# Duplicating the high half of the queries across partition halves for the split-precision score matmuls

A Trainium2 kernel in raw Bass, reviewed for correctness before it was run.

## The reference

~~~python
import math
import jax, jax.numpy as jnp
from jax import lax
import numpy as np
D_MODEL = 1024
BATCH = 1
SEQ = 512
DEPTH = 2
CHUNK = 64
Q_BLOCK = 128
HEAD_DIM = 64
N_HEADS_DIFF = 4
DIFF_V_DIM = 2 * HEAD_DIM
N_HEADS_SB = 8
N_HEADS_FOX = 8
W_DIFF = N_HEADS_DIFF * DIFF_V_DIM
W_SB = N_HEADS_SB * HEAD_DIM
W_FOX = N_HEADS_FOX * HEAD_DIM
D_MIX = W_DIFF + W_SB + W_FOX
ROT_DIM = HEAD_DIM // 4
ROPE_THETA = 500000.0
NORM_EPS = 1e-6
IN_SPLITS = [W_DIFF, W_DIFF, W_DIFF, W_DIFF,
             W_SB, W_SB, W_SB, W_SB,
             W_FOX, W_FOX, W_FOX, W_FOX,
             N_HEADS_FOX]
D_IN = sum(IN_SPLITS)
def rms_norm(x, gain):
    xf = x.astype(jnp.float32)
    y = xf * lax.rsqrt(jnp.mean(xf * xf, axis=-1, keepdims=True) + NORM_EPS)
    return (y * gain.astype(jnp.float32)).astype(x.dtype)
def rope_tables(seq):
    pos = jnp.arange(seq, dtype=jnp.float32)
    inv_freq = ROPE_THETA ** (-jnp.arange(0, ROT_DIM, 2, dtype=jnp.float32) / ROT_DIM)
    ang = pos[:, None] * inv_freq[None, :]
    return jnp.cos(ang), jnp.sin(ang)
def apply_partial_rope(t, cos, sin):
    rot, rest = t[..., :ROT_DIM], t[..., ROT_DIM:]
    r1, r2 = rot[..., :ROT_DIM // 2], rot[..., ROT_DIM // 2:]
    rot = jnp.concatenate([r1 * cos - r2 * sin, r2 * cos + r1 * sin], axis=-1).astype(t.dtype)
    return jnp.concatenate([rot, rest], axis=-1)
def diff_attention(q, k, v, lam, lambda_init, sub_gain):
    seq = q.shape[3]
    scale = q.shape[-1] ** -0.5
    chunk_id = jnp.arange(seq) // CHUNK
    outs = []
    for i in range(seq // Q_BLOCK):
        q0, q1 = i * Q_BLOCK, (i + 1) * Q_BLOCK
        s = jnp.einsum('bhcqd,bhckd->bhcqk', q[:, :, :, q0:q1], k[:, :, :, :q1]).astype(jnp.float32) * scale
        allowed = chunk_id[:q1][None, :] <= chunk_id[q0:q1][:, None]
        p = jax.nn.softmax(jnp.where(allowed, s, -jnp.inf), axis=-1)
        w = p[:, :, 0] - lam * p[:, :, 1]
        outs.append(jnp.einsum('bhqk,bhkd->bhqd', w, v[:, :, :q1].astype(jnp.float32)))
    o = jnp.concatenate(outs, axis=2)
    return rms_norm(o, sub_gain) * (1.0 - lambda_init)
def stick_breaking_attention(q, k, v):
    seq = q.shape[2]
    scale = q.shape[-1] ** -0.5
    pos = jnp.arange(seq)
    outs = []
    for i in range(seq // Q_BLOCK):
        q0, q1 = i * Q_BLOCK, (i + 1) * Q_BLOCK
        z = jnp.einsum('bhqd,bhkd->bhqk', q[:, :, q0:q1], k[:, :, :q1]).astype(jnp.float32) * scale
        strict = pos[:q1][None, :] < pos[q0:q1][:, None]
        log_keep = jnp.where(strict, jax.nn.log_sigmoid(-z), 0.0)
        log_rest = lax.cumsum(log_keep, axis=3, reverse=True) - log_keep
        a = jnp.where(strict, jnp.exp(jax.nn.log_sigmoid(z) + log_rest), 0.0)
        outs.append(jnp.einsum('bhqk,bhkd->bhqd', a, v[:, :, :q1].astype(jnp.float32)))
    return jnp.concatenate(outs, axis=2)
def forgetting_attention(q, k, v, cum_log_f):
    seq = q.shape[2]
    scale = q.shape[-1] ** -0.5
    pos = jnp.arange(seq)
    outs = []
    for i in range(seq // Q_BLOCK):
        q0, q1 = i * Q_BLOCK, (i + 1) * Q_BLOCK
        logits = jnp.einsum('bhqd,bhkd->bhqk', q[:, :, q0:q1], k[:, :, :q1]).astype(jnp.float32) * scale
        logits = logits + cum_log_f[:, :, q0:q1, None] - cum_log_f[:, :, None, :q1]
        causal = pos[:q1][None, :] <= pos[q0:q1][:, None]
        p = jax.nn.softmax(jnp.where(causal, logits, -jnp.inf), axis=-1)
        outs.append(jnp.einsum('bhqk,bhkd->bhqd', p, v[:, :, :q1].astype(jnp.float32)))
    return jnp.concatenate(outs, axis=2)
def hybrid_layer(x, w_in, f_bias, lam_vec, subln, w_out, g_pre, g_post, layer_idx, cos, sin):
    b, s, _ = x.shape
    dt = x.dtype
    h = rms_norm(x, g_pre)
    p = h @ w_in
    split_at = np.cumsum(IN_SPLITS)[:-1].tolist()
    qa, ka, va, ga, qs, ks, vs, gs, qf, kf, vf, gf, ff = jnp.split(p, split_at, axis=-1)
    def heads(t, n, d):
        return t.reshape(b, s, n, d).transpose(0, 2, 1, 3)
    def merge(t):
        return t.transpose(0, 2, 1, 3).reshape(b, s, -1).astype(dt)
    qa = apply_partial_rope(qa.reshape(b, s, N_HEADS_DIFF, 2, HEAD_DIM).transpose(0, 2, 3, 1, 4), cos, sin)
    ka = apply_partial_rope(ka.reshape(b, s, N_HEADS_DIFF, 2, HEAD_DIM).transpose(0, 2, 3, 1, 4), cos, sin)
    lambda_init = 0.8 - 0.6 * math.exp(-0.3 * layer_idx)
    lv = lam_vec.astype(jnp.float32)
    lam = jnp.exp(jnp.sum(lv[0] * lv[1])) - jnp.exp(jnp.sum(lv[2] * lv[3])) + lambda_init
    ya = merge(diff_attention(qa, ka, heads(va, N_HEADS_DIFF, DIFF_V_DIM), lam, lambda_init, subln))
    ya = ya * jax.nn.silu(ga)
    yb = merge(stick_breaking_attention(heads(qs, N_HEADS_SB, HEAD_DIM), heads(ks, N_HEADS_SB, HEAD_DIM),
                                        heads(vs, N_HEADS_SB, HEAD_DIM)))
    yb = yb * jax.nn.silu(gs)
    log_f = jax.nn.log_sigmoid((ff + f_bias).astype(jnp.float32)).transpose(0, 2, 1)
    cum_log_f = jnp.cumsum(log_f, axis=-1)
    yc = merge(forgetting_attention(heads(qf, N_HEADS_FOX, HEAD_DIM), heads(kf, N_HEADS_FOX, HEAD_DIM),
                                    heads(vf, N_HEADS_FOX, HEAD_DIM), cum_log_f))
    yc = yc * jax.nn.silu(gf)
    y = jnp.concatenate([ya, yb, yc], axis=-1) @ w_out
    return x + rms_norm(y, g_post)
def first_inputs(seed: int = 0) -> dict:
    key = jax.random.key(seed)
    ks = jax.random.split(key, 8)
    x = jax.random.normal(ks[0], (BATCH, SEQ, D_MODEL), jnp.float32)
    w_in = jax.random.normal(ks[1], (DEPTH, D_MODEL, D_IN), jnp.float32) * D_MODEL ** -0.5
    forget_bias = jax.random.uniform(ks[2], (DEPTH, N_HEADS_FOX), jnp.float32, minval=1.0, maxval=4.0)
    diff_lambda = 0.1 * jax.random.normal(ks[3], (DEPTH, 4, HEAD_DIM), jnp.float32)
    diff_subln = 1.0 + 0.02 * jax.random.normal(ks[4], (DEPTH, DIFF_V_DIM), jnp.float32)
    w_out = jax.random.normal(ks[5], (DEPTH, D_MIX, D_MODEL), jnp.float32) * D_MIX ** -0.5
    pre_norm = 1.0 + 0.02 * jax.random.normal(ks[6], (DEPTH, D_MODEL), jnp.float32)
    post_norm = 1.0 + 0.02 * jax.random.normal(ks[7], (DEPTH, D_MODEL), jnp.float32)
    return {"x": x, "w_in": w_in, "forget_bias": forget_bias, "diff_lambda": diff_lambda,
            "diff_subln": diff_subln, "w_out": w_out, "pre_norm": pre_norm, "post_norm": post_norm}
def first_block(x, w_in, forget_bias, diff_lambda, diff_subln, w_out, pre_norm, post_norm):
    cos, sin = rope_tables(x.shape[1])
    for l in range(DEPTH):
        x = hybrid_layer(x, w_in[l], forget_bias[l], diff_lambda[l], diff_subln[l], w_out[l],
                         pre_norm[l], post_norm[l], l, cos, sin)
    return x
DEPTH_2 = 1
D_RNN = 1024
N_LRU_BLOCKS = 16
LRU_BLOCK = D_RNN // N_LRU_BLOCKS
CONV_WIDTH = 4
LRU_C = 8.0
ATTN_GROUPS = ((128, 1), (512, 4), (2048, 16))
N_GROUPS = len(ATTN_GROUPS)
HEADS_PER_GROUP = 4
HEAD_DIM_2 = 128
ATTN_WIDTH = N_GROUPS * HEADS_PER_GROUP * HEAD_DIM_2
ATTN_OUT_WIDTH = HEADS_PER_GROUP * HEAD_DIM_2
ROPE_DIM = HEAD_DIM_2 // 4
N_BRANCHES = 2
D_FF = ((8 * D_MODEL // 3 + 255) // 256) * 256
IN_WIDTH = 2 * D_RNN + 3 * ATTN_WIDTH + N_BRANCHES * D_MODEL
EPS = 1e-6
NEG = -1e30
def rms_norm_2(x, g):
    xf = x.astype(jnp.float32)
    y = xf * lax.rsqrt(jnp.mean(xf * xf, axis=-1, keepdims=True) + EPS)
    return (y * g.astype(jnp.float32)).astype(x.dtype)
def causal_depthwise_conv(x, w, b):
    y = lax.conv_general_dilated(
        x, w[:, None, :].astype(x.dtype), window_strides=(1,),
        padding=((CONV_WIDTH - 1, 0),), dimension_numbers=('NWC', 'WIO', 'NWC'),
        feature_group_count=x.shape[-1])
    return y + b.astype(x.dtype)
def rg_lru(x, w_rg, b_rg, w_ig, b_ig, lam):
    B, S, _ = x.shape
    xf = x.astype(jnp.float32)
    xb = xf.reshape(B, S, N_LRU_BLOCKS, LRU_BLOCK)
    r = jax.nn.sigmoid(jnp.einsum('bsnc,ncd->bsnd', xb, w_rg.astype(jnp.float32)).reshape(B, S, D_RNN) + b_rg.astype(jnp.float32))
    i = jax.nn.sigmoid(jnp.einsum('bsnc,ncd->bsnd', xb, w_ig.astype(jnp.float32)).reshape(B, S, D_RNN) + b_ig.astype(jnp.float32))
    log_a = -LRU_C * r * jax.nn.softplus(-lam.astype(jnp.float32))
    a = jnp.exp(log_a)
    mult = jnp.sqrt(-jnp.expm1(2.0 * log_a))
    mult = jnp.where(jnp.arange(S)[None, :, None] == 0, 1.0, mult)
    u = mult * (i * xf)
    def combine(left, right):
        a1, b1 = left
        a2, b2 = right
        return a1 * a2, a2 * b1 + b2
    _, h = lax.associative_scan(combine, (a, u), axis=1)
    return h.astype(x.dtype)
def partial_rope(t, cos, sin):
    half = ROPE_DIM // 2
    t1 = t[..., :half]
    t2 = t[..., half:ROPE_DIM]
    return jnp.concatenate([t1 * cos - t2 * sin, t2 * cos + t1 * sin, t[..., ROPE_DIM:]], axis=-1)
def dilated_window_attention(q, k, v, window, dilation):
    B, S, H, Dh = q.shape
    w_sub = window // dilation
    L = -(-S // dilation)
    nb = -(-L // Q_BLOCK)
    Lp = nb * Q_BLOCK
    pad = Lp * dilation - S
    def to_blocks(t):
        t = jnp.pad(t.astype(jnp.float32), ((0, 0), (0, pad), (0, 0), (0, 0)))
        t = t.reshape(B, Lp, dilation, H, Dh).transpose(0, 2, 1, 3, 4)
        return t.reshape(B, dilation, nb, Q_BLOCK, H, Dh)
    def with_prev(t):
        prev = jnp.pad(t[:, :, :-1], ((0, 0), (0, 0), (1, 0), (0, 0), (0, 0), (0, 0)))
        return jnp.concatenate([prev, t], axis=3)
    qb = to_blocks(q)
    kb = with_prev(to_blocks(k))
    vb = with_prev(to_blocks(v))
    qi = jnp.arange(Q_BLOCK)[:, None]
    kj = jnp.arange(2 * Q_BLOCK)[None, :]
    diff = qi + Q_BLOCK - kj
    band = (diff >= 0) & (diff <= w_sub)
    has_prev = (jnp.arange(nb)[:, None, None] > 0) | (kj[None] >= Q_BLOCK)
    mask = band[None] & has_prev
    s = jnp.einsum('brnqhc,brnkhc->brnhqk', qb, kb)
    s = jnp.where(mask[None, None, :, None], s, NEG)
    m = jnp.max(s, axis=-1, keepdims=True)
    p = jnp.exp(s - m)
    den = jnp.sum(p, axis=-1, keepdims=True)
    o = jnp.einsum('brnhqk,brnkhc->brnqhc', p, vb) / jnp.swapaxes(den, 3, 4)
    lse = jnp.swapaxes((m + jnp.log(den))[..., 0], 3, 4)
    o = o.reshape(B, dilation, Lp, H, Dh).transpose(0, 2, 1, 3, 4).reshape(B, Lp * dilation, H, Dh)[:, :S]
    lse = lse.reshape(B, dilation, Lp, H).transpose(0, 2, 1, 3).reshape(B, Lp * dilation, H)[:, :S]
    return o, lse
def second_inputs(seed: int = 0) -> dict:
    key = jax.random.key(seed)
    ks = jax.random.split(key, 24)
    f32 = jnp.float32
    def nrm(k, shape, fan_in):
        return jax.random.normal(k, shape, f32) * (fan_in ** -0.5)
    def gain(k):
        return 1.0 + 0.02 * jax.random.normal(k, (DEPTH_2, D_MODEL), f32)
    x = jax.random.normal(ks[0], (BATCH, SEQ, D_MODEL), f32)
    offset = jax.random.randint(ks[1], (BATCH, 1), 0, 4096, dtype=jnp.int32)
    positions = offset + jnp.arange(SEQ, dtype=jnp.int32)[None, :]
    u = jax.random.uniform(ks[2], (DEPTH_2, D_RNN), f32, 0.9, 0.999)
    a_base = u ** (1.0 / LRU_C)
    lru_lambda = jnp.log(a_base) - jnp.log1p(-a_base)
    return {
        "x": x,
        "positions": positions,
        "pre_mix_norm": gain(ks[3]),
        "w_in": nrm(ks[4], (DEPTH_2, D_MODEL, IN_WIDTH), D_MODEL),
        "conv_w": nrm(ks[5], (DEPTH_2, CONV_WIDTH, D_RNN), CONV_WIDTH),
        "conv_b": 0.01 * jax.random.normal(ks[6], (DEPTH_2, D_RNN), f32),
        "w_rg": nrm(ks[7], (DEPTH_2, N_LRU_BLOCKS, LRU_BLOCK, LRU_BLOCK), LRU_BLOCK),
        "b_rg": 0.01 * jax.random.normal(ks[8], (DEPTH_2, D_RNN), f32),
        "w_ig": nrm(ks[9], (DEPTH_2, N_LRU_BLOCKS, LRU_BLOCK, LRU_BLOCK), LRU_BLOCK),
        "b_ig": 0.01 * jax.random.normal(ks[10], (DEPTH_2, D_RNN), f32),
        "lru_lambda": lru_lambda,
        "w_lru_proj": nrm(ks[11], (DEPTH_2, D_RNN, D_MODEL), D_RNN),
        "w_attn_proj": nrm(ks[12], (DEPTH_2, ATTN_OUT_WIDTH, D_MODEL), ATTN_OUT_WIDTH),
        "w_out": nrm(ks[13], (DEPTH_2, D_MODEL, D_MODEL), D_MODEL),
        "post_mix_norm": gain(ks[14]),
        "pre_ffn_norm": gain(ks[15]),
        "w_ffn_gate": nrm(ks[16], (DEPTH_2, D_MODEL, D_FF), D_MODEL),
        "w_ffn_up": nrm(ks[17], (DEPTH_2, D_MODEL, D_FF), D_MODEL),
        "w_ffn_down": nrm(ks[18], (DEPTH_2, D_FF, D_MODEL), D_FF),
        "post_ffn_norm": gain(ks[19]),
    }
def second_block(x, positions, pre_mix_norm, w_in, conv_w, conv_b, w_rg, b_rg, w_ig, b_ig,
              lru_lambda, w_lru_proj, w_attn_proj, w_out, post_mix_norm, pre_ffn_norm,
              w_ffn_gate, w_ffn_up, w_ffn_down, post_ffn_norm):
    B, S, _ = x.shape
    dt = x.dtype
    inv_freq = ROPE_THETA ** (-jnp.arange(0, ROPE_DIM, 2, dtype=jnp.float32) / ROPE_DIM)
    ang = positions.astype(jnp.float32)[..., None] * inv_freq
    cos = jnp.cos(ang)[:, :, None, :].astype(dt)
    sin = jnp.sin(ang)[:, :, None, :].astype(dt)
    split_at = np.cumsum([D_RNN, D_RNN, ATTN_WIDTH, ATTN_WIDTH, ATTN_WIDTH]).tolist()
    for l in range(DEPTH_2):
        h = rms_norm_2(x, pre_mix_norm[l])
        proj = h @ w_in[l].astype(dt)
        xr, gr, q, k, v, gates = jnp.split(proj, split_at, axis=-1)
        xr = causal_depthwise_conv(xr, conv_w[l], conv_b[l])
        xr = rg_lru(xr, w_rg[l], b_rg[l], w_ig[l], b_ig[l], lru_lambda[l])
        y_lru = (xr * jax.nn.gelu(gr)) @ w_lru_proj[l].astype(dt)
        q = q.reshape(B, S, N_GROUPS, HEADS_PER_GROUP, HEAD_DIM_2)
        k = k.reshape(B, S, N_GROUPS, HEADS_PER_GROUP, HEAD_DIM_2)
        v = v.reshape(B, S, N_GROUPS, HEADS_PER_GROUP, HEAD_DIM_2)
        q = partial_rope(q, cos[:, :, None], sin[:, :, None]) * (HEAD_DIM_2 ** -0.5)
        k = partial_rope(k, cos[:, :, None], sin[:, :, None])
        outs, lses = [], []
        for g, (window, dilation) in enumerate(ATTN_GROUPS):
            o_g, lse_g = dilated_window_attention(q[:, :, g], k[:, :, g], v[:, :, g], window, dilation)
            outs.append(o_g)
            lses.append(lse_g)
        o = jnp.stack(outs, axis=2)
        wts = jax.nn.softmax(jnp.stack(lses, axis=2), axis=2)
        o = jnp.sum(wts[..., None] * o, axis=2).reshape(B, S, ATTN_OUT_WIDTH).astype(dt)
        y_attn = o @ w_attn_proj[l].astype(dt)
        g_lru, g_attn = jnp.split(jax.nn.sigmoid(gates), N_BRANCHES, axis=-1)
        mix = (g_lru * y_lru + g_attn * y_attn) @ w_out[l].astype(dt)
        x = x + rms_norm_2(mix, post_mix_norm[l])
        h = rms_norm_2(x, pre_ffn_norm[l])
        f = (jax.nn.silu(h @ w_ffn_gate[l].astype(dt)) * (h @ w_ffn_up[l].astype(dt))) @ w_ffn_down[l].astype(dt)
        x = x + rms_norm_2(f, post_ffn_norm[l])
    return x
def setup_inputs(seed=0):
    out = dict(first_inputs(seed))
    for name, value in second_inputs(seed + 1).items():
        if name != "x":
            out[name + "_2"] = value
    return out
def reference(
    x, w_in, forget_bias, diff_lambda, diff_subln, w_out, pre_norm, post_norm, positions_2,
    pre_mix_norm_2, w_in_2, conv_w_2, conv_b_2, w_rg_2, b_rg_2, w_ig_2, b_ig_2, lru_lambda_2,
    w_lru_proj_2, w_attn_proj_2, w_out_2, post_mix_norm_2, pre_ffn_norm_2, w_ffn_gate_2,
    w_ffn_up_2, w_ffn_down_2, post_ffn_norm_2,
):
    x = first_block(
        x, w_in, forget_bias, diff_lambda, diff_subln, w_out, pre_norm, post_norm,
    )
    return second_block(
        x, positions_2, pre_mix_norm_2, w_in_2, conv_w_2, conv_b_2, w_rg_2, b_rg_2, w_ig_2,
        b_ig_2, lru_lambda_2, w_lru_proj_2, w_attn_proj_2, w_out_2, post_mix_norm_2,
        pre_ffn_norm_2, w_ffn_gate_2, w_ffn_up_2, w_ffn_down_2, post_ffn_norm_2,
    )
_drawn_inputs = setup_inputs
def setup_inputs(seed=0):
    import zlib
    import numpy as np
    out = dict(_drawn_inputs(seed))
    spreads = {}
    factors = {'diff_subln': 2.907,
     'pre_mix_norm_2': 3.445,
     'b_rg_2': 38.574,
     'b_ig_2': 27.355,
     'post_mix_norm_2': 5.13,
     'pre_ffn_norm_2': 12.353,
     'post_ffn_norm_2': 55.121,
     'conv_b_2': 4.478}
    for name, (base, spread) in spreads.items():
        noise = np.random.default_rng([zlib.crc32(name.encode()), seed]).standard_normal(out[name].shape)
        drawn = base * np.exp(spread * noise) if base else spread * noise
        out[name] = __import__('jax').numpy.asarray(drawn.astype(out[name].dtype))
    for name, factor in factors.items():
        out[name] = (out[name] * factor).astype(out[name].dtype)
    return out
~~~

## The kernel before

This version passed the check below.

Parts that the change does not touch are left out, as marked.

~~~python
import math
import numpy as np
import concourse.bass as bass
from concourse import mybir
S, D, P = 512, 1024, 128
TT, DC = S // P, D // P
DEPTH, HD = 2, 64
KINDS = ("diff", "sb", "fox")
ROT1, ROT2 = 16, 32
H2, G2 = 4, 3
D_FF = 2816
FC = D_FF // P
NEG = -1e30
EPS = 1e-6
BC = 2
COLS = 512
RING = 4
LAM_INIT = [0.8 - 0.6 * math.exp(-0.3 * l) for l in range(DEPTH)]
HEADS_AT = {"diff": (10, 13, 16, 18), "sb": (11, 13, 16, 18), "fox": (12, 14, 16, 18), "dil": (8, 13, 17, 18)}
ATT_STEPS = 19
NORM_CHUNKS = (range(DC // 2), range(DC // 2, DC))
LRU_EARLY = 7
S0, S1, BT, BO = 4, 5, 6, 7
MASKS = ("causal", "strict", "chunk", "prev", "mod4d", "mod4", "mod16d", "mod16")
def plan():
    groups, steps, blocks = [], [], []
    def dense(tag, rows, orient, **more):
        g = dict(tag=tag, n=rows // BC, orient=orient, index=len(groups), first=len(blocks), **more)
        groups.append(g)
# ... lines 30 to 138 left out
    for st in steps:
# ... lines 140 to 160 left out
        elif st[0] == "att":
# ... lines 162 to 189 left out
            if n in HEADS_AT[kind] and part == 1:
                p = HEADS_AT[kind].index(n)
                take(("Y", l, kind, p), BT)
                mark("y_high", (l, kind, p))
# ... lines 194 to 199 left out
STEPS, GROUPS, BLOCKS, USE, MARKS = plan()
NB = len(BLOCKS)
def build(nc, x, wstream, w_ff, f_bias, lam_vec, subln, gains, post_gains, masks, ident_in, sel_in, rope1, positions,
          inv_freq, conv_w, conv_b, w_gates, b_gates, lru_lambda, x_spill, out):
    f32, f32r, bf16, i32 = mybir.dt.float32, mybir.dt.float32r, mybir.dt.bfloat16, mybir.dt.int32
    ALU, ACT, AX = mybir.AluOpType, mybir.ActivationFunctionType, mybir.AxisListType
# ... lines 206 to 212 left out
    x_res = at("x_res", [P, TT, D], f32)
    vhl = at("vhl", [P, TT, 8, 2, HD], f32r, cursor[0] - TT * D * 4)
    mix = x_res[:, :, :].rearrange("p t (a s) -> p (t a) s", s=S)
    act_at = cursor[0]
# ... lines 217 to 236 left out
    gate = at("gate", [P, 4, S], f32)
    q_dup = at("q_dup", [P, 4, 2, S], f32r)
    q_low = at("q_low", [P, 4, 2, S], f32r)
    k_hl = at("k_hl", [P, 4, 2, S], f32r)
# ... lines 241 to 244 left out
    wff_hl = at("wff_hl", [P, 2, DC, 8], f32r)
    lv = at("lv", [P, DEPTH, 4, HD], f32)
    lru_am = at("lru_am", [P, DC, 2, S], f32, arena)
    lru_hl = at("lru_hl", [P, DC, 2, S], f32r, arena)
    PAD = 4
# ... lines 250 to 252 left out
    q2 = at("q2", [P, G2 * H2, S], f32, over)
    k2 = at("k2", [P, G2 * H2, S], f32, over + 24576)
    v2 = at("v2", [P, TT, G2 * H2 * P], f32, over + 49152)
    hid_hl = at("hid_hl", [P, FC, 2, S], f32r, arena)
    cursor[0] = max(cursor[0], arena + FC * 2 * S * 4)
    mask_b = at("mask_b", [P, len(MASKS) + 1, P], bf16)
    ident = at("ident", [P, P], f32)
    sel = at("sel", [P, 8], f32)
    y_sq = at("y_sq", [P, P], f32)
    ones = at("ones", [P, 1], f32)
    zero = at("zero", [P, 1], f32)
    eps = at("eps", [P, 1], f32)
    g_pre = at("g_pre", [P, 4, DC], f32)
    g_post = at("g_post", [P, D], f32)
    fb = at("fb", [8, DEPTH], f32)
    sub_g = at("sub_g", [P, DEPTH], f32)
    rope_1 = at("rope_1", [P, 2, TT, ROT1 // 2], f32)
    rope_2 = at("rope_2", [P, 2, TT, ROT2 // 2], f32)
    ang = at("ang", [P, TT, ROT2 // 2], f32)
    red = at("red", [P, 2, TT, ROT2 // 2], f32)
    turns = at("turns", [P, 2, TT, ROT2 // 2], f32)
    posi = at("posi", [P, TT], i32)
    posf = at("posf", [P, TT], f32)
    invf = at("invf", [P, ROT2 // 2], f32)
    cw = at("cw", [P, DC, 4], f32)
    cb = at("cb", [P, DC], f32)
    wg = probs[:, 0:4, :].rearrange("p a (b n) -> p (a b) n", n=P)
    bg = at("bg", [P, 2, DC], f32)
    lam8 = at("lam8", [P, 3, DC], f32)
    stat = at("stat", [P, 64], f32)
    sums = at("sums", [P, 2, 4], f32)
    nmax = at("nmax", [P, 2, 4], f32)
    rinv = at("rinv", [P, 4, 2], f32)
    lam = at("lam", [P, 8], f32)
    bank = [nc.alloc_psum_tensor(f"bank{i}", [P, S], f32) for i in range(8)]
    s_high_done = nc.alloc_semaphore("high_done")
    s_low_done = nc.alloc_semaphore("low_done")
    s_block_used = nc.alloc_semaphore("block_used")
    s_consts = nc.alloc_semaphore("consts")
    s_first = nc.alloc_semaphore("first")
    s_dve_step = nc.alloc_semaphore("dve_step")
    s_act_step = nc.alloc_semaphore("act_step")
    s_rows_max = nc.alloc_semaphore("rows_max")
    s_sticks = nc.alloc_semaphore("sticks")
    s_qk_high = nc.alloc_semaphore("qk_high")
    s_v_high = nc.alloc_semaphore("v_high")
    s_p_high = nc.alloc_semaphore("p_high")
    s_soft = nc.alloc_semaphore("soft")
    s_pv_done = nc.alloc_semaphore("pv_done")
    s_rms = nc.alloc_semaphore("rms")
    s_y_high = nc.alloc_semaphore("y_high")
    s_y_low = nc.alloc_semaphore("y_low")
    x_in = [nc.alloc_semaphore(f"x_in{t}") for t in range(TT)]
    s_x_new = nc.alloc_semaphore("x_new")
    s_h_scale = nc.alloc_semaphore("h_scale")
    s_h_rows = nc.alloc_semaphore("h_rows")
    s_norm_high = nc.alloc_semaphore("norm_high")
    s_gain_in = nc.alloc_semaphore("gain_in")
    s_roped = nc.alloc_semaphore("roped")
    s_ff_split = nc.alloc_semaphore("ff_split")
    s_ff_log = nc.alloc_semaphore("ff_log")
    s_ck_ready = nc.alloc_semaphore("ck_ready")
    s_lam_dots = nc.alloc_semaphore("lam_dots")
    s_lam_exp = nc.alloc_semaphore("lam_exp")
    s_spilled = nc.alloc_semaphore("spilled")
    s_wg_in = nc.alloc_semaphore("wg_in")
    s_conv_done = nc.alloc_semaphore("conv_done")
    s_ix_done = nc.alloc_semaphore("ix_done")
    s_exp_done = nc.alloc_semaphore("exp_done")
    s_am_done = nc.alloc_semaphore("am_done")
    s_mult_done = nc.alloc_semaphore("mult_done")
    s_lru_val = nc.alloc_semaphore("lru_val")
    s_lru_high = nc.alloc_semaphore("lru_high")
    s_lru_low = nc.alloc_semaphore("lru_low")
    s_lam_log = nc.alloc_semaphore("lam_log")
    s_lam8_ready = nc.alloc_semaphore("lam8_ready")
    s_ang_ready = nc.alloc_semaphore("ang_ready")
    s_sin_done = nc.alloc_semaphore("sin_done")
    s_mix_high = nc.alloc_semaphore("mix_high")
    s_mix_low = nc.alloc_semaphore("mix_low")
    s_hid_val = nc.alloc_semaphore("hid_val")
    s_hid_high = nc.alloc_semaphore("hid_high")
    s_hid_low = nc.alloc_semaphore("hid_low")
    s_x_back = nc.alloc_semaphore("x_back")
    s_stored = nc.alloc_semaphore("stored")
    s_y_scale = nc.alloc_semaphore("y_scale")
    s_setup = nc.alloc_semaphore("setup")
    loaded = [nc.alloc_semaphore(f"loaded{i}") for i in range(RING)]
    bank_full = [nc.alloc_semaphore(f"bank_full{i}") for i in range(8)]
    bank_free = [nc.alloc_semaphore(f"bank_free{i}") for i in range(8)]
    def full(key):
# ... lines 344 to 360 left out
    def group_drained(g):
        return [drained(("dense", g["index"], j)) for j in range(4)]
    def group_turned(g):
        return [drained(("rope", g["index"], j)) for j in range(4)]
    def geometry(kind, a, i):
        first = max(i - 1, 0) if kind == "dil" and a == 0 else 0
# ... lines 367 to 370 left out
                return "causal" if kb == i else "prev"
            return ("mod4", "mod16")[a - 1] + ("d" if kb == i else "")
        return {"diff": "chunk", "sb": "strict", "fox": "causal"}[kind] if kb == i else None
    def p_slot(kind, n, a):
        return (n % 2) * (3 if kind == "dil" else 2) + a
    def operand(g):
        if g["tag"] == "o" or (g["tag"] == "mix" and g["which"] == 1):
            return y_hl
        if g["tag"] == "mix":
            return lru_hl
        return hid_hl if g["tag"] == "down" else act_hl
    LAST = [group("o", l=l, ki=len(KINDS) - 1, m=1)["index"] for l in range(DEPTH)]
    LAST += [group("o2", m=1)["index"], group("down", m=1)["index"]]
    AFTER_NORM = {("qk", 0, 0, 0): 0, ("qk", 1, 0, 0): 1, ("xr", 0, 0, 0): 2, ("ffn", 0, 0, 0): 3}
    def values_before(gi):
        n = 0
        for st in STEPS:
            if st == ("drain", gi):
                return n
            if st[0] == "att" and 0 <= st[3] - 2 < 16 and st[4] == 0:
                n += len(value_maps(st[2]))
    def prev_kind(l, kind):
        order = [(i, k) for i in range(DEPTH) for k in KINDS]
        return order[order.index((l, kind)) - 1]
    def norm_blocks(i):
        n = 0
        for st in STEPS:
            if st[:2] == ("norm", i):
                return n
            n += st[0] == "block" and st[4][-1] == 3
    def o_end(l, kind):
        order = [(i, k) for i in range(DEPTH) for k in KINDS] + [(2, "dil")]
        pl, pk = order[order.index((l, kind)) - 1]
        g = group("o", l=pl, kind=pk, m=1)
        return g["first"] + g["n"]
    def ready(pe, l, kind, m=0):
        if kind == "dil":
            for g in range(G2):
                for done_tile in group_turned(group("q2", g=g)):
                    pe.wait_ge(*done_tile)
                for done_tile in group_turned(group("k2", g=g)):
                    pe.wait_ge(*done_tile)
            return
        for done_tile in (group_turned if kind == "diff" else group_drained)(group("qk", l=l, kind=kind, m=m)):
            pe.wait_ge(*done_tile)
        if kind == "fox":
            pe.wait_ge(s_ck_ready, l + 1)
    def values_ready(pe, l, kind):
        for v in ([group("v2", g=g) for g in range(G2)] if kind == "dil" else [group("v", l=l, kind=kind)]):
            for done_tile in group_drained(v):
                pe.wait_ge(*done_tile)
    FIRST = [(ident, ident_in), (g_pre, gains)]
    CONSTS = [(mask_b, masks), (sel, sel_in), (wff, w_ff),
              (fb, f_bias), (lv, lam_vec), (sub_g, subln), (rope_1, rope1), (posi, positions),
              (invf, inv_freq), (cw, conv_w), (cb, conv_b), (bg, b_gates), (lam8[:, 0], lru_lambda)]
    def whole(t):
        return t if isinstance(t, bass.AP) else t[tuple(slice(None) for _ in t.shape)]
    with nc.Block() as block:
        @block.sync
        def _(sp):
            for t in range(TT):
                sp.dma_start(x_res[:, t, :], x.rearrange("b (t p) d -> p (b t) d", p=P)[:, t, :]).then_inc(x_in[t], 16)
                if t == 0:
                    for dst, src in FIRST:
                        sp.dma_start(whole(dst), whole(src)).then_inc(s_first, 16)
            for b in range(RING):
                if b == 2:
                    for dst, src in CONSTS:
                        sp.dma_start(whole(dst), whole(src)).then_inc(s_consts, 16)
                sp.dma_start(w_raw[:, b, :], wstream[b]).then_inc(loaded[b], 16)
            with sp.Fori(1, NB // RING) as turn:
                for slot in range(RING):
                    sp.wait_ge(s_block_used, turn * RING + slot - RING + 1)
                    sp.dma_start(w_raw[:, slot, :], wstream[bass.ds(turn * RING + slot, 1)].rearrange("a p n -> (a p) n"))\
                        .then_inc(loaded[slot], 16)
            for b in range(NB // RING * RING, NB):
                sp.wait_ge(s_block_used, b - RING + 1)
                sp.dma_start(w_raw[:, b % RING, :], wstream[b]).then_inc(loaded[b % RING], 16)
            for t in range(TT):
                sp.wait_ge(s_x_new, 3 * TT + t + 1)
                sp.dma_start(out.rearrange("b (t p) d -> p (b t) d", p=P)[:, t, :], x_res[:, t, :]).then_inc(s_stored, 16)
            sp.wait_ge(s_stored, 16 * TT)
        @block.gpsimd
        def _(pool):
            def low(b, slot):
                pool.wait_ge(s_high_done, b + 1)
                nc.gpsimd.tensor_tensor(
                    w_hl[:, slot, 1].rearrange("p c n -> p (c n)"), w_raw[:, slot, :],
                    w_hl[:, slot, 0].rearrange("p c n -> p (c n)").bitcast(f32),
                    ALU.subtract).then_inc(s_low_done, 1)
            with pool.Fori(0, NB // RING) as turn:
# ... lines 462 to 466 left out
        def _(pe):
# ... lines 468 to 476 left out
            def product(b, gi, k, tiles):
                g = GROUPS[gi]
                A, w = operand(g), w_hl[:, b % RING]
                if tiles[0] == 0:
                    last = (k + 1) * BC
                    if g["tag"] == "o":
                        pe.wait_ge(s_y_low, MARKS["y_low", (g["l"], g["kind"], last - 1)])
                    if g["tag"] == "mix":
                        if g["which"] == 0:
# ... lines 486 to 533 left out
            def rope_turn(gi, nth):
                pe.wait_ge(s_roped, nth)
                if nth == 1:
                    pe.wait_ge(s_first, 16 * len(FIRST))
                for j in range(4):
                    if earlier(("rope", gi, j))[1] > 0:
# ... lines 540 to 544 left out
            def scores(l, kind, n):
                p, i = n // 4, n % 4
                for a in unit_maps(kind):
# ... lines 548 to 550 left out
                    to = bank_of(("S", l, kind, n, a))
                    rows, keys = slice(i * P, (i + 1) * P), slice(first * P, (first + nb) * P)
                    if kind == "dil":
                        pe.matmul(to[:, 0:nb * P], q2[:, a * H2 + p, rows], k2[:, a * H2 + p, keys], start=True, stop=False)
                    else:
                        pe.matmul(to[:, 0:nb * P], q_dup[:, p, a, rows], k_hl[:, p, a, keys], start=True, stop=False)
                        pe.matmul(to[:, 0:nb * P], q_low[:, p, a, rows], k_hl[:, p, a, keys], start=False, stop=False)
                    if kind == "fox":
# ... lines 559 to 619 left out
            for st in STEPS:
# ... lines 621 to 626 left out
                elif st[0] == "ropeturn":
                    ropes += 1
                    rope_turn(st[1], ropes)
                    if ropes == 1:
                        pe.wait_ge(s_consts, 16 * len(CONSTS))
                elif st[:2] == ("lru", "decide"):
                    gates(st[2])
                elif st[0] == "att":
# ... lines 635 to 648 left out
                    else:
# ... lines 650 to 652 left out
                        if n in HEADS_AT[kind]:
                            heads_turn(l, kind, HEADS_AT[kind].index(n))
        @block.scalar
        def _(act):
            step = [0]
            def link(ins):
                step[0] += 1
                ins.then_inc(s_act_step, 1)
                act.wait_ge(s_act_step, step[0])
            def high(b):
# ... lines 663 to 665 left out
                nc.scalar.activation(w_hl[:, b % RING, 0].rearrange("p c n -> p (c n)"), w_raw[:, b % RING, :],
                                     ACT.Copy).then_inc(s_high_done, 1)
            def row_scale(src, t, at_, first=None):
                lo = 0 if first is None else D // 2
                link(nc.scalar.activation(probs[:, 0:2, :].rearrange("p a s -> p (a s)")[:, lo:D], src[:, t, lo:D],
                                          ACT.Square, accum_out=stat[:, at_ + t:at_ + t + 1]))
                link(nc.scalar.activation(stat[:, at_ + 4 + t:at_ + 5 + t], stat[:, at_ + t:at_ + t + 1], ACT.Ln,
                                          bias=eps[:, 0:1] if first is None else first, scale=1.0 / D))
                return nc.scalar.activation(stat[:, at_ + 8 + t:at_ + 9 + t], stat[:, at_ + 4 + t:at_ + 5 + t],
                                            ACT.Exp, scale=-0.5)
            def norm_row(i, t):
                if i == 0:
# ... lines 678 to 681 left out
            def norm(i):
                if i == 0:
                    act.preload_act_table_set("natural_log_exp_and_others")
                    act.wait_ge(s_setup, 1)
                    for t in range(TT):
                        norm_row(0, t)
                    act.wait_ge(s_first, 16 * len(FIRST))
                act.dma_start(g_post[:, :], post_gains[i:i + 1, :].partition_broadcast(P)).then_inc(s_gain_in, 16)
                if i > 0:
                    act.wait_ge(s_block_used, norm_blocks(i))
            def norm_high(i, part):
                for c in NORM_CHUNKS[part]:
                    act.wait_ge(*full(("norm", i, c)))
                    nc.scalar.activation(act_hl[:, c, 0, :], bank_of(("norm", i, c))[:, :], ACT.Copy,
                                         scale=g_pre[:, i, c:c + 1]).then_inc(s_norm_high, 1)
            def forget(l):
                act.wait_ge(*drained(("ff", l)))
                link(nc.scalar.activation(ff_log, ff_in, ACT.Abs))
                link(nc.scalar.activation(ff_log, ff_log, ACT.Exp, scale=-1.0))
                nc.scalar.activation(ff_log, ff_log, ACT.Ln, bias=ones[0:8, 0:1]).then_inc(s_ff_log, 1)
                act.wait_ge(s_lam_dots, l + 1)
                nc.scalar.activation(lam[:, 2:4], lam[:, 0:2], ACT.Exp).then_inc(s_lam_exp, 1)
            def drain(gi):
# ... lines 705 to 712 left out
                if tag in ("qk", "q2", "k2") and g["orient"] == "tok":
                    before = [x["index"] for x in GROUPS[:gi] if x["orient"] == "tok" and x["tag"] in ("qk", "q2", "k2")]
                    if before:
                        act.wait_ge(*full(("rope", before[-1], 3)))
                if tag == "g" and (g["l"], g["ki"]) != (0, 0):
                    act.wait_ge(s_y_low, MARKS["y_low", prev_kind(g["l"], g["kind"]) + (3,)])
                for j in range(4):
                    act.wait_ge(*tile_full(gi, j))
                    ps = bank[j]
                    done = freed(("dense", gi, j))
                    if tag in ("qk", "q2", "k2") and g["orient"] == "tok":
                        nc.scalar.activation(tok_tmp[:, j, :], ps[:, :], ACT.Copy).then_inc(done, 1)
                    elif tag == "qk":
                        qk_high(g, j, ps)
                    elif tag == "v" and g["kind"] != "diff":
                        nc.scalar.activation(vhl[:, j, :, 1, :], ps[:, :].rearrange("p (h d) -> p h d", d=HD), ACT.Copy)\
                            .then_inc(s_v_high, 1)
                    elif tag == "v":
                        nc.scalar.activation(vv[:, j, :], ps[:, :], ACT.Copy).then_inc(done, 1)
                    elif tag == "v2":
                        nc.scalar.activation(v2[:, j, g["g"] * COLS:(g["g"] + 1) * COLS], ps[:, :], ACT.Copy).then_inc(done, 1)
                    elif tag == "g":
                        nc.scalar.activation(gate[:, j, :], ps[:, :], ACT.Silu).then_inc(done, 1)
                    elif tag == "xr":
                        nc.scalar.activation(xpad[:, 4 * g["m"] + j, PAD:], ps[:, :], ACT.Copy).then_inc(done, 1)
                    elif tag == "gr":
                        nc.scalar.activation(gelu[:, 4 * g["m"] + j, :], ps[:, :], ACT.Gelu_apprx_tanh).then_inc(done, 1)
                    elif tag == "gate" and g["which"] == 0:
                        if j == 0:
                            act.wait_ge(s_spilled, 32)
                        nc.scalar.activation(mix[:, 4 * g["m"] + j, :], ps[:, :], ACT.Sigmoid).then_inc(done, 1)
                    elif tag == "gate":
                        if j == 0:
                            act.wait_ge(s_pv_done, values_before(gi))
                        nc.scalar.activation(sig[:, 4 * g["m"] + j, :], ps[:, :], ACT.Sigmoid).then_inc(done, 1)
                    elif tag == "ffn" and j < 2:
                        n = 2 * g["m"] + j
                        if n - 1 > 0:
                            act.wait_ge(s_hid_val, n - 1)
                        nc.scalar.activation(probs[:, j, :], ps[:, :], ACT.Silu).then_inc(done, 1)
                    elif tag == "ffn":
                        n = 2 * g["m"] + j - 2
                        act.wait_ge(s_hid_val, n + 1)
                        nc.scalar.activation(hid_hl[:, n, 0, :], probs[:, j, :], ACT.Copy).then_inc(s_hid_high, 1)
                if tag == "g":
                    act.preload_act_table_set("sigmoid_and_others" if g["kind"] == "sb" else "natural_log_exp_and_others")
            def qk_high(g, j, ps):
                p, heads_ = 2 * g["m"] + j // 2, (slice(0, HD), slice(HD, P))
                if j % 2 == 0:
                    if (g["l"], g["ki"]) != (0, 0):
                        act.wait_ge(*full(("S",) + prev_kind(g["l"], g["kind"]) + (4 * p + 3, 1)))
                    for a in range(2):
                        for rows in heads_:
                            ins = nc.scalar.activation(q_dup[rows, p, a, :], ps[heads_[a], :], ACT.Copy, scale=HD ** -0.5)
                else:
                    for a in range(2):
                        ins = nc.scalar.activation(k_hl[heads_[a], p, a, :], ps[heads_[a], :], ACT.Copy)
                ins.then_inc(s_qk_high, 1)
            def rope(gi):
                g = GROUPS[gi]
                for j in range(4):
                    act.wait_ge(*full(("rope", gi, j)))
                    ps = bank_of(("rope", gi, j))
                    if g["tag"] == "qk":
                        qk_high(g, j, ps)
                        continue
                    scale = {"q2": (2 * HD) ** -0.5}.get(g["tag"], 1.0)
                    dst = {"q2": q2, "k2": k2}[g["tag"]]
                    nc.scalar.activation(dst[:, g["g"] * H2 + j, :], ps[:, :], ACT.Copy, scale=scale)\
                        .then_inc(freed(("rope", gi, j)), 1)
            def soften(l, kind, n):
                par = n % 2
                if n >= 2:
                    act.wait_ge(*full(("T", l, kind, n - 2, value_maps(kind)[-1])))
                for a in unit_maps(kind):
                    _, nb = geometry(kind, a, n % 4)
                    row = probs[:, p_slot(kind, n, a), 0:nb * P]
                    ps = bank_of(("S", l, kind, n, a))[:, 0:nb * P]
                    if kind == "sb":
                        act.wait_ge(*full(("S", l, kind, n, a)))
                        nc.scalar.activation(row, ps, ACT.Sigmoid)
                        nc.scalar.activation(ps, ps, ACT.Sigmoid, scale=-1.0).then_inc(s_sticks, 1)
                        continue
                    if kind != "dil" or a == 0:
                        act.wait_ge(s_rows_max, MARKS["rows_max", (l, kind, n, a)])
                    b = 0 if kind == "dil" else a
                    in_bank = kind == "diff" and a == 1
                    nc.scalar.activation(ps if in_bank else row, ps, ACT.Exp, bias=nmax[:, par, b:b + 1],
                                         accum_out=sums[:, par, a:a + 1])\
                        .then_inc(s_soft if in_bank else freed(("S", l, kind, n, a)), 1)
            def turned(l, kind, n, a):
                _, nb = geometry(kind, a, n % 4)
                m = USE["map", l, kind, n, a]
                act.wait_ge(*full(("T", l, kind, n, a)))
                if m > 2:
                    act.wait_ge(s_pv_done, m - 2)
                ps = bank_of(("T", l, kind, n, a))[:, 0:nb * P]
                if kind in ("sb", "fox"):
                    nc.scalar.activation(pt_hl[:, m % 3, 0, 0:nb * P], ps, ACT.Copy).then_inc(s_p_high, 1)
                    return
                nc.scalar.activation(probs_t[:, m % 3, 0:nb * P], ps, ACT.Copy).then_inc(freed(("T", l, kind, n, a)), 1)
            def row_rms(l, n):
                act.wait_ge(s_pv_done, USE["map", l, "diff", n, 0] + 1)
                link(nc.scalar.activation(y_sq[:, :], bank[BO][:, 0:P], ACT.Square, accum_out=stat[:, 16:17]))
                link(nc.scalar.activation(stat[:, 17:18], stat[:, 16:17], ACT.Ln, bias=eps[:, 0:1], scale=1.0 / P))
                nc.scalar.activation(stat[:, 18 + n % 2:19 + n % 2], stat[:, 17:18], ACT.Exp, scale=-0.5)\
                    .then_inc(s_rms, 1)
            def heads(l, kind, p):
# ... lines 821 to 824 left out
                else:
                    act.wait_ge(*drained(("Y", l, kind, p)))
                    src = y_tmp[:, :]
                if p == 0 and (l, kind) != (0, KINDS[0]):
                    act.wait_ge(s_block_used, o_end(l, kind))
                nc.scalar.activation(y_hl[:, p, 0, :], src, ACT.Copy).then_inc(s_y_high, 1)
            def lru(part, c):
                if part == "decide":
                    if c == 0:
                        link(nc.scalar.activation(lam8[:, 1], lam8[:, 0], ACT.Abs))
                        link(nc.scalar.activation(lam8[:, 1], lam8[:, 1], ACT.Exp, scale=-1.0))
                        nc.scalar.activation(lam8[:, 1], lam8[:, 1], ACT.Ln, bias=ones[:, 0:1]).then_inc(s_lam_log, 1)
                    act.wait_ge(*full(("r", c)))
# ... lines 838 to 844 left out
                elif part == "decay":
                    act.wait_ge(*drained(("r", c)))
                    if c == 0:
                        act.wait_ge(s_lam8_ready, 1)
                    nc.scalar.activation(lru_am[:, c, 1, :], xpad[:, c, PAD:], ACT.Tanh, scale=lam8[:, 2, c:c + 1])
                    nc.scalar.activation(lru_am[:, c, 0, :], xpad[:, c, PAD:], ACT.Exp, scale=lam8[:, 2, c:c + 1])\
                        .then_inc(s_exp_done, 1)
                elif part == "scale":
                    act.wait_ge(s_am_done, c + 1)
                    nc.scalar.activation(lru_am[:, c, 1, :], lru_am[:, c, 1, :], ACT.Sqrt, scale=-1.0)\
                        .then_inc(s_mult_done, 1)
                else:
                    act.wait_ge(s_lru_val, c + 1)
                    nc.scalar.activation(lru_hl[:, c, 0, :], gelu[:, c, :], ACT.Copy).then_inc(s_lru_high, 1)
            def first_half(i):
                y = y_ffn if i == 3 else y_acc
# ... lines 861 to 863 left out
                for t in range(TT):
                    act.wait_ge(*drained(("dense", LAST[i] - 1, t)))
                    link(nc.scalar.activation(probs[:, 0, :], y[:, t, 0:D // 2], ACT.Square,
                                              accum_out=stat[:, 40 + t:41 + t]))
                link(nc.scalar.activation(stat[:, 44:48], stat[:, 40:44], ACT.Identity, bias=eps[:, 0:1], scale=1.0 / D))
            def post(i):
                y = y_ffn if i == 3 else y_acc
# ... lines 871 to 879 left out
            for st in STEPS:
# ... lines 881 to 883 left out
                elif st[0] == "drain":
                    drain(st[1])
                    if st[1] + 1 in LAST:
                        first_half(LAST.index(st[1] + 1))
                elif st[0] == "norm":
                    norm(st[1])
# ... lines 890 to 931 left out
                elif st[0] == "mixsplit":
                    for c in range(4 * st[1], 4 * st[1] + 4):
                        act.wait_ge(*drained(("dense", group("mix", m=st[1], which=1)["index"], c % 4)))
                        nc.scalar.activation(act_hl[:, c, 0, :], mix[:, c, :], ACT.Copy).then_inc(s_mix_high, 1)
                elif st[0] == "post":
                    post(st[1])
        @block.vector
        def _(dve):
            step = [0]
            def link(ins):
                step[0] += 1
                ins.then_inc(s_dve_step, 1)
                dve.wait_ge(s_dve_step, step[0])
            def setup():
# ... lines 946 to 951 left out
            def setup_constants():
                dve.wait_ge(s_consts, 16 * len(CONSTS))
                link(nc.vector.tensor_copy(sel_r[:, :], sel[:, :]))
                for l in range(DEPTH):
# ... lines 956 to 962 left out
            def norm(i):
                if i == 0:
                    dve.wait_ge(s_first, 16 * len(FIRST))
                    for t in range(TT):
                        norm_row(0, t)
# ... lines 968 to 998 left out
            def drain(gi, tiles=range(4)):
# ... lines 1000 to 1005 left out
                if tag == "v" and g["kind"] != "diff":
                    for j in range(4):
                        dve.wait_ge(s_v_high, MARKS["v_high", (gi, j)])
                        nc.vector.tensor_tensor(vhl[:, j, :, 0, :], bank[j][:, :].rearrange("p (h d) -> p h d", d=HD),
                                                vhl[:, j, :, 1, :].bitcast(f32), ALU.subtract)\
# ... lines 1011 to 1014 left out
                for j in tiles:
# ... lines 1016 to 1020 left out
                    if tag == "o":
# ... lines 1022 to 1024 left out
                        else:
                            dve.wait_ge(*drained(("dense", group("o", l=g["l"], ki=g["ki"] - 1, m=g["m"])["index"], j)))
                            nc.vector.tensor_tensor(dst, ps[:, :], dst, ALU.add).then_inc(done, 1)
                    elif tag == "o2":
# ... lines 1029 to 1052 left out
            def qk_low(g, j, key):
                p, heads_ = 2 * g["m"] + j // 2, (slice(0, HD), slice(HD, P))
                dve.wait_ge(s_qk_high, MARKS["qk_high", (g["index"], j)])
                ps = bank_of(key)
                for a, rows in enumerate(heads_):
# ... lines 1058 to 1061 left out
                    else:
                        ins = nc.vector.tensor_tensor(k_hl[heads_[1 - a], p, a, :], ps[rows, :],
                                                      k_hl[rows, p, a, :].bitcast(f32), ALU.subtract)
                ins.then_inc(freed(key), 1)
            def rope_low(gi):
                if GROUPS[gi]["tag"] == "qk":
# ... lines 1068 to 1090 left out
            def stick(l, kind, n, a):
# ... lines 1092 to 1094 left out
                back = ps[:, 0:nb * P][:, ::-1]
                dve.wait_ge(s_sticks, MARKS["sticks", (l, kind, n, a)])
                link(nc.vector.tensor_tensor_scan(back, back, zero[:, 0:1].broadcast_to([P, nb * P]), 1.0, ALU.mult, ALU.add))
                nc.vector.tensor_tensor(row, ps[:, 1:nb * P], row, ALU.mult).then_inc(freed(("S", l, kind, n, a)), 1)
# ... lines 1099 to 1112 left out
            def inverses(l, kind, n):
                par = n % 2
                if kind == "diff":
                    dve.wait_ge(*drained(("S", l, kind, n, 0)))
                    dve.wait_ge(s_soft, MARKS["soft", (l, kind, n, 1)])
                else:
                    for a in unit_maps(kind):
# ... lines 1120 to 1132 left out
            def turned(l, kind, n, a):
# ... lines 1134 to 1137 left out
                if kind in ("sb", "fox"):
                    dve.wait_ge(s_p_high, MARKS["p_high", (l, kind, n, a)])
                    nc.vector.tensor_tensor(pt_hl[:, m % 3, 1, 0:nb * P], ps, pt_hl[:, m % 3, 0, 0:nb * P].bitcast(f32),
                                            ALU.subtract).then_inc(done, 1)
# ... lines 1142 to 1146 left out
            def outputs(l, kind, n):
# ... lines 1148 to 1152 left out
                if kind == "diff":
                    dve.wait_ge(s_rms, MARKS["rms", (l, kind, n)])
                    nc.vector.tensor_scalar(dst, o[:, 0:P], stat[:, 18 + n % 2:19 + n % 2], None, ALU.mult).then_inc(done, 1)
                    return
# ... lines 1157 to 1161 left out
                if kind == "sb":
                    nc.vector.tensor_reduce(heads_, passes, AX.X, ALU.add).then_inc(done, 1)
                    return
                both = o[:, 2 * P:3 * P].rearrange("p (a d) -> p a d", a=2)
# ... lines 1166 to 1168 left out
            def heads(l, kind, p):
                dve.wait_ge(*full(("Y", l, kind, p)))
                ps = bank_of(("Y", l, kind, p))
                if kind == "dil":
                    dve.wait_ge(s_y_high, MARKS["y_high", (l, kind, p)])
                    nc.vector.tensor_tensor(y_hl[:, p, 1, :], ps[:, :], y_hl[:, p, 0, :].bitcast(f32), ALU.subtract)\
                        .then_inc(freed(("Y", l, kind, p)), 1)
# ... lines 1176 to 1180 left out
                nc.vector.scalar_tensor_tensor(out=y_tmp[:, :], in0=ps[:, :], scalar=scalar, in1=gate[:, p, :],
                                               op0=ALU.mult, op1=ALU.mult).then_inc(freed(("Y", l, kind, p)), 1)
                dve.wait_ge(s_y_high, MARKS["y_high", (l, kind, p)])
                dve.wait_ge(*drained(("Y", l, kind, p)))
                nc.vector.tensor_tensor(y_hl[:, p, 1, :], y_tmp[:, :], y_hl[:, p, 0, :].bitcast(f32), ALU.subtract)\
                    .then_inc(s_y_low, 1)
                dve.wait_ge(s_y_low, MARKS["y_low", (l, kind, p)])
            def convolve(c):
                if c % 4 == 0:
# ... lines 1190 to 1237 left out
            def angles():
# ... lines 1239 to 1255 left out
                PI = 3.1415925
# ... lines 1257 to 1327 left out
def kernel(**inputs):
# ... lines 1329 to 1411 left out
    for name, v in given.items():
        given[name] = v = np.ascontiguousarray(v)
        args[name] = nc.dram_tensor(name, v.shape, mybir.dt.from_np(v.dtype), kind="ExternalInput").ap()
    args["x_spill"] = nc.dram_tensor("x_spill", (P, TT, D), mybir.dt.float32, kind="Internal").ap()
    args["out"] = nc.dram_tensor("out", (1, S, D), mybir.dt.float32, kind="ExternalOutput").ap()
# ... lines 1417 to 1419 left out
~~~

## The change

The score matmul contracts 128 partitions: `k_hl` holds the high and low parts of a key head in its two halves, and `q_dup` needs the same rounded query in both. ACT used to write both halves from PSUM with four activations per query tile. Now it writes only the home half of each head, and two SBUF-to-SBUF DMAs on the ACT queue copy that half across. A new semaphore, `s_q_dup`, counts the copies, and PE waits on it in `ready` before it uses the queries of group `m`.

~~~diff
--- before.py
+++ after.py
@@ -294,8 +294,9 @@
     s_act_step = nc.alloc_semaphore("act_step")
     s_rows_max = nc.alloc_semaphore("rows_max")
     s_sticks = nc.alloc_semaphore("sticks")
     s_qk_high = nc.alloc_semaphore("qk_high")
+    s_q_dup = nc.alloc_semaphore("q_dup_done")
     s_v_high = nc.alloc_semaphore("v_high")
     s_p_high = nc.alloc_semaphore("p_high")
     s_soft = nc.alloc_semaphore("soft")
     s_pv_done = nc.alloc_semaphore("pv_done")
@@ -412,8 +413,9 @@
                     pe.wait_ge(*done_tile)
             return
         for done_tile in (group_turned if kind == "diff" else group_drained)(group("qk", l=l, kind=kind, m=m)):
             pe.wait_ge(*done_tile)
+        pe.wait_ge(s_q_dup, 32 * (4 * (len(KINDS) * l + KINDS.index(kind)) + 2 * m + 2))
         if kind == "fox":
             pe.wait_ge(s_ck_ready, l + 1)
     def values_ready(pe, l, kind):
         for v in ([group("v2", g=g) for g in range(G2)] if kind == "dil" else [group("v", l=l, kind=kind)]):
@@ -761,14 +763,17 @@
                 if j % 2 == 0:
                     if (g["l"], g["ki"]) != (0, 0):
                         act.wait_ge(*full(("S",) + prev_kind(g["l"], g["kind"]) + (4 * p + 3, 1)))
                     for a in range(2):
-                        for rows in heads_:
-                            ins = nc.scalar.activation(q_dup[rows, p, a, :], ps[heads_[a], :], ACT.Copy, scale=HD ** -0.5)
+                        ins = nc.scalar.activation(q_dup[heads_[a], p, a, :], ps[heads_[a], :], ACT.Copy, scale=HD ** -0.5)
                 else:
                     for a in range(2):
                         ins = nc.scalar.activation(k_hl[heads_[a], p, a, :], ps[heads_[a], :], ACT.Copy)
                 ins.then_inc(s_qk_high, 1)
+                if j % 2 == 0:
+                    act.wait_ge(s_qk_high, MARKS["qk_high", (g["index"], j)])
+                    for a in range(2):
+                        act.dma_start(q_dup[heads_[1 - a], p, a, :].bitcast(f32), q_dup[heads_[a], p, a, :].bitcast(f32)).then_inc(s_q_dup, 16)
             def rope(gi):
                 g = GROUPS[gi]
                 for j in range(4):
                     act.wait_ge(*full(("rope", gi, j)))
~~~

## The check

The check is the build for the chip, then a run in the instruction-level simulator with its race detector on. The run must end, and the outputs must be finite and agree with the reference within bounds. The ways it can end:

A. it passes
B. a data race: two accesses to the same memory (SBUF, PSUM or DRAM) that nothing orders, a PSUM bank conflict among them
C. a semaphore race: a wait that different increments can meet, or an increment or clear that is not ordered with a wait and can change what the wait sees
D. deadlock or hang: instructions wait on each other for ever, whether the build finds the cycle, the simulator stops, or the run times out
E. NaN or inf turns up in an output or on the way
F. wrong values: finite, but they differ from the reference by more than the check allows
G. a read of memory that was never written or still holds another tile's data, or an access out of bounds
H. the build refuses the kernel: no space, an operand or instruction that the hardware rules do not allow, or a check of the builder such as low-precision accumulation
I. the chip stops the program with an error

## The review, before the run

**Coverage and layout.** For head `a`, ACT writes `q_dup[heads_[a], p, a, :]` and the DMA fills `q_dup[heads_[1 - a], p, a, :]`. The two halves together cover all 128 partitions. Shapes are 64 x 512 on both sides. Both sides are bitcast to f32, so the bits move unchanged and no dtype cast is asked of an ACT-queue DMA. Values should equal those of the old version.

**Source ready for the DMA.** `act.wait_ge(s_qk_high, MARKS["qk_high", (g["index"], j)])` precedes the DMAs. That is the same mark DVE's `qk_low` uses after the same increment, so both activations have landed. ACT waits only for its own finished work. Safe, and no cycle.

**Overwriting while in use.** Before refilling slot `p`, ACT waits for `full(("S",) + prev_kind(...) + (4 * p + 3, 1))`. PE's earlier reads are over by then. Safe, provided PE's own wait really covered the earlier DMA.

**DVE.** `qk_low` subtracts `q_dup` and waits only for `s_qk_high`. Its query branch is not shown. The key branch reads `k_hl[rows, p, a, :]`, the home half. If the query branch does the same, it is safe. If it reads the other half, it races with the DMA.

**f32r.** `q_dup` feeds an f32r matmul and half of it is now written through an f32 view. The bits are already rounded. A producer check in the build could still object, but no line shown proves that one exists.

**Counts.** Each query tile issues two DMAs of 16, and each group has query tiles `j = 0, 2`. That is 64 per group and 128 per kind. The wait `32 * (4 * K + 2 * m + 2)`, with K the kind's running index, gives 128K + 64 for m = 0 and 128K + 128 for m = 1. The final total is 768. The arithmetic is exact and every target is reachable, so there is no hang.

**Identity of the increments.** This place deserves the least trust. The wait for m = 0 is an intermediate value of a semaphore shared by all the copies. It is sound only if no DMA of m = 1 can have incremented before the four DMAs of m = 0 are complete. ACT never waits on `s_q_dup`. After m = 0 it goes on to m = 1 and issues four more DMAs.

The slot guard names the previous kind's scores, so it does not order m = 1 of this kind after PE's m = 0 wait. For the first kind there is no guard at all.

Take K = 0. With three m = 0 copies complete and one still moving, the count is 48. One finished m = 1 copy makes it 64, by the sum; when early engine completions of the m = 1 copies fill the count instead, PE reads a `q_dup` half that has not arrived. The Trainium skill's page "DMA: Bandwidth & Descriptors" says DMAs finish independently, even on one queue. It reports this very case and asks for one semaphore per in-flight slot.

The kernel elsewhere follows that rule: `x_in[t]` and `loaded[slot]` are separate, and `s_consts` and `s_first` are awaited only at full totals.

What could save it is a schedule in which ACT drains m = 1 only after `soften` of unit 0 of the same kind, since that waits for scores behind PE's wait. `plan()` is mostly hidden. The visible clues point the other way:
- `o` (two groups of 2 blocks) and `g` (4 blocks) must precede the first heads turn at step 10 to 12.
- `qk` m = 0, m = 1 and `v` add 12 blocks, making 20 per kind against 19 attention steps.
- The guard on the previous kind's unit `4 * p + 3` fits query groups prepared during the previous kind's attention.

For the first kind both groups then precede unit 0, and its m = 0 wait can be met by increments of either group.

**Other.** One more semaphore is small beside the 256 on the core, of which some are reserved. No new SBUF or PSUM is used.

Chances: A 27, B 14, C 42, D 2, E 1, F 2, G 2, H 9, I 1.

Forecast: C

## The result

The version failed with a semaphore race.

~~~text
SemaphoreRace: PE (I-672) waits for semaphore $110 q_dup_done >= 64, which can be met by Activation (I-11415) (incremented it to 16), Activation (I-11416) (incremented it to 32), Activation (I-11424) (incremented it to 48), Activation (I-11425) (incremented it to 64) and also by Activation (I-11450) (incremented it to 80), Activation (I-11451) (incremented it to 96), Activation (I-11459) (incremented it to 112), Activation (I-11460) (incremented it to 128): on hardware the wait may pass after either.
~~~

## The repair

A later version passed the same check. Against the failing version:

~~~diff
--- before.py
+++ after.py
@@ -289,19 +289,19 @@
     s_low_done = nc.alloc_semaphore("low_done")
     s_block_used = nc.alloc_semaphore("block_used")
     s_consts = nc.alloc_semaphore("consts")
     s_first = nc.alloc_semaphore("first")
     s_dve_step = nc.alloc_semaphore("dve_step")
     s_act_step = nc.alloc_semaphore("act_step")
     s_rows_max = nc.alloc_semaphore("rows_max")
     s_sticks = nc.alloc_semaphore("sticks")
     s_qk_high = nc.alloc_semaphore("qk_high")
-    s_q_dup = nc.alloc_semaphore("q_dup_done")
+    s_q_dup = [nc.alloc_semaphore(f"q_dup_done{m}") for m in range(2)]
     s_v_high = nc.alloc_semaphore("v_high")
     s_p_high = nc.alloc_semaphore("p_high")
     s_soft = nc.alloc_semaphore("soft")
     s_pv_done = nc.alloc_semaphore("pv_done")
     s_rms = nc.alloc_semaphore("rms")
     s_y_high = nc.alloc_semaphore("y_high")
     s_y_low = nc.alloc_semaphore("y_low")
     x_in = [nc.alloc_semaphore(f"x_in{t}") for t in range(TT)]
     s_x_new = nc.alloc_semaphore("x_new")
@@ -408,19 +408,19 @@
         if kind == "dil":
             for g in range(G2):
                 for done_tile in group_turned(group("q2", g=g)):
                     pe.wait_ge(*done_tile)
                 for done_tile in group_turned(group("k2", g=g)):
                     pe.wait_ge(*done_tile)
             return
         for done_tile in (group_turned if kind == "diff" else group_drained)(group("qk", l=l, kind=kind, m=m)):
             pe.wait_ge(*done_tile)
-        pe.wait_ge(s_q_dup, 32 * (4 * (len(KINDS) * l + KINDS.index(kind)) + 2 * m + 2))
+        pe.wait_ge(s_q_dup[m], 64 * (len(KINDS) * l + KINDS.index(kind) + 1))
         if kind == "fox":
             pe.wait_ge(s_ck_ready, l + 1)
     def values_ready(pe, l, kind):
         for v in ([group("v2", g=g) for g in range(G2)] if kind == "dil" else [group("v", l=l, kind=kind)]):
             for done_tile in group_drained(v):
                 pe.wait_ge(*done_tile)
     FIRST = [(ident, ident_in), (g_pre, gains)]
     CONSTS = [(mask_b, masks), (sel, sel_in), (wff, w_ff),
               (fb, f_bias), (lv, lam_vec), (sub_g, subln), (rope_1, rope1), (posi, positions),
@@ -766,19 +766,19 @@
                     for a in range(2):
                         ins = nc.scalar.activation(q_dup[heads_[a], p, a, :], ps[heads_[a], :], ACT.Copy, scale=HD ** -0.5)
                 else:
                     for a in range(2):
                         ins = nc.scalar.activation(k_hl[heads_[a], p, a, :], ps[heads_[a], :], ACT.Copy)
                 ins.then_inc(s_qk_high, 1)
                 if j % 2 == 0:
                     act.wait_ge(s_qk_high, MARKS["qk_high", (g["index"], j)])
                     for a in range(2):
-                        act.dma_start(q_dup[heads_[1 - a], p, a, :].bitcast(f32), q_dup[heads_[a], p, a, :].bitcast(f32)).then_inc(s_q_dup, 16)
+                        act.dma_start(q_dup[heads_[1 - a], p, a, :].bitcast(f32), q_dup[heads_[a], p, a, :].bitcast(f32)).then_inc(s_q_dup[g["m"]], 16)
             def rope(gi):
                 g = GROUPS[gi]
                 for j in range(4):
                     act.wait_ge(*full(("rope", gi, j)))
                     ps = bank_of(("rope", gi, j))
                     if g["tag"] == "qk":
                         qk_high(g, j, ps)
                         continue
                     scale = {"q2": (2 * HD) ** -0.5}.get(g["tag"], 1.0)
~~~

## Why

**The fault.** Three lines make it together. `s_q_dup = nc.alloc_semaphore("q_dup_done")` gives one semaphore to every copy. `.then_inc(s_q_dup, 16)` lets both query groups of all kinds raise it. `pe.wait_ge(s_q_dup, 32 * (4 * (len(KINDS) * l + KINDS.index(kind)) + 2 * m + 2))` waits, for m = 0, in the middle of a kind's total.

**The arithmetic.** Write K for `len(KINDS) * l + KINDS.index(kind)`. The wait in the message is `>= 64`. From 32 * (4K + 2m + 2) = 64 only K = 0, m = 0 follows. So I-672 is PE's wait for the first query group of `diff` in layer 0.

Each query tile issues two copies (`for a in range(2)`), and a group has query tiles `j = 0` and `j = 2`. A group therefore raises the semaphore by 4 * 16 = 64, and a kind by 128. The message lists eight ACT instructions, in pairs, raising it to 16 through 128. That is one kind's worth: the four up to 64 are the ones the formula intends, and the four from 80 to 128 belong to the other group, m = 1.

**The order of events.** ACT waits on `s_qk_high` before it issues a pair, so the source is ready. It never waits on `s_q_dup`, so it goes on while copies are in flight. The slot guard `act.wait_ge(*full(("S",) + prev_kind(g["l"], g["kind"]) + (4 * p + 3, 1)))` is skipped for the first kind. For a later kind it names the previous kind's scores. Neither holds the m = 1 copies behind PE's m = 0 wait.

The other waits in `ready` do not help. They follow `group_turned` or `group_drained` (`fox` adds `s_ck_ready`, which no copy raises). Where DVE's `qk_low` raises those, it has waited on `s_qk_high`, which the activations raise, not the copies.

So three finished m = 0 copies (48), the engines of the fourth that are done and early engine completions of the m = 1 copies also give 64. PE may then read a half of `q_dup` that a copy has not yet filled.

**The repair.** Three changed lines act as one:
- `s_q_dup` becomes a list of two semaphores, one per group.
- The copy raises `s_q_dup[g["m"]]`.
- PE waits for `64 * (len(KINDS) * l + KINDS.index(kind) + 1)` on `s_q_dup[m]`.

All three are needed, and the repair holds nothing else. For the first kind the m = 1 copies no longer count towards `s_q_dup[0]`, so its wait for 64 needs all four m = 0 copies, provided the second kind's copies are held back.

From each kind to the next, the first included, the slot guard does that ordering. The next kind's m = 0 copies use `p = 0` and `p = 1`, and wait for scores of units 3 and 7 of the present kind. PE issues those after its m = 0 wait, because it needs that wait before unit 0. The m = 1 copies use `p = 2` and `p = 3`, and wait for units 11 and 15, after the m = 1 queries were first needed at unit 8. Each wait thus meets only its own increments. This cures the fault rather than silencing the check, and the repaired version passed.

**Not settled.** The message names only one wait. The m = 0 waits of later kinds have the same form. In the failing version an m = 1 wait might also be topped up by the next kind's `p = 0` copies, whose guard is already met at unit 3. That depends on where `ready` is called for m = 1, in lines left out; not run separately.

## On a chip

Yes, it could do harm: PE could pass the wait while one copy is still moving and multiply with a `q_dup` half that is unwritten or still holds an earlier kind's queries, giving wrong scores without an error. This rests on the code and on the Trainium skill's page "DMA: Bandwidth & Descriptors", which reports stale reads on trn2 when two DMAs in flight share one semaphore; this kernel was not run on a chip.

## The review in hindsight

The forecast was right. The deciding step was to pass from the totals, which are exact, to asking which copies make up the 64: "With three m = 0 copies complete and one still moving, the count is 48. One finished m = 1 copy makes it 64", though on this one queue it takes early engine completions of the m = 1 copies, not a whole finished one. The message names that very wait, with the same two sets of increments.

One small gap remains. The review examined only the m = 0 wait against the m = 1 copies. It did not test the m = 1 target, 128K + 128, against the next kind's m = 0 copies. The guard `(4 * p + 3, 1)` gives unit 3 for `p = 0`, so that case deserved a line too.

The two side doubts, DVE's read of `q_dup` in `qk_low` and the f32 bitcast into an f32r buffer, did not bring the version down. The repaired version leaves both as they were and passes.

## What to carry to other kernels

When a change replaces engine writes by DMAs that count on one semaphore, matching totals are not enough. For each wait, list every DMA on its semaphore that may be issued before the wait passes, and ask whether a later one can stand in for an earlier one. A target below the sum of all copies that can be issued before the wait passes is unsound unless something holds the later copies back until the earlier ones have landed; the Trainium skill's page "DMA: Bandwidth & Descriptors" asks for one semaphore per in-flight slot. When splitting the semaphore, check also that the guard on reuse of the buffer holds the next round's increments behind the present wait.
